# A change to a kernel

A Trainium2 kernel in Tile for eight cores. Each change is traced through the code before it is run; then its result is given, and at the end why.

## The inputs

From the reference program:

~~~python
D_MODEL = 1024
BATCH = 1
SEQ = 128
DEPTH = 2
DEC_BATCH = 1
DEC_SEQ = 256
PAST_LEN = 128
GRID_W = 64
HEAD_DIM = 64
D_ATT = D_MODEL // 2
D_CMLP = D_MODEL // 4
D_CONV = D_MODEL - D_ATT - D_CMLP
D_MIX = D_ATT + D_CMLP + D_CONV
H_ATT = D_ATT // HEAD_DIM
H_CMLP = D_CMLP // HEAD_DIM
CHUNK = 128
CONV_W = 3
NA_KH = 8
NA_KW = 16
NA_QB = 16
NA_KB = 32
D_IN = 3 * D_ATT + 2 * D_CMLP + 3 * D_CONV
D_FF = 2816
N_EXPERTS = 8
TOP_K = 2
N_MOD = 6
EPS = 1e-6
NEG_INF = -1e30
N_DENSE = (DEPTH + 1) // 2
N_MOE = DEPTH // 2
kernel_name = "hybrid_natten_gmlp_shortconv_dit_step"
_drawn_inputs = setup_float32
def setup_float32(seed: int = 0) -> dict:
    key = jax.random.key(0)
    ks = jax.random.split(key, 24)
    nrm = lambda k, shape, s: jax.random.normal(k, shape, jnp.float32) * s
    cache_shape = (DEC_BATCH, DEPTH, PAST_LEN, H_ATT, HEAD_DIM)
    return {
        'x_prompt': nrm(ks[0], (BATCH, SEQ, D_MODEL), 1.0),
        'x_sample': nrm(ks[1], (DEC_BATCH, DEC_SEQ, D_MODEL), 1.0),
        'cache_k': nrm(ks[2], cache_shape, 1.0),
        'cache_v': nrm(ks[3], cache_shape, 1.0),
        'c': nrm(ks[4], (DEC_BATCH, D_MODEL), 1.0),
        'c_ctx': nrm(ks[5], (D_MODEL,), 1.0),
        'w_ada': nrm(ks[6], (DEPTH, D_MODEL, N_MOD * D_MODEL), 0.5 * D_MODEL ** -0.5),
        'b_ada': nrm(ks[7], (DEPTH, N_MOD * D_MODEL), 0.01),
        'norm_g': 1.0 + nrm(ks[8], (DEPTH, 4, D_MODEL), 0.01),
        'w_in': nrm(ks[9], (DEPTH, D_MODEL, D_IN), D_MODEL ** -0.5),
        'w_out': nrm(ks[10], (DEPTH, D_MIX, D_MODEL), D_MIX ** -0.5),
        'rpb': nrm(ks[11], (DEPTH, H_ATT, 2 * NA_KH - 1, 2 * NA_KW - 1), 0.1),
        'g_v': 1.0 + nrm(ks[12], (DEPTH, D_CMLP), 0.01),
        'w_s': nrm(ks[13], (DEPTH, H_CMLP, CHUNK, CHUNK), CHUNK ** -0.5),
        'b_s': 1.0 + nrm(ks[14], (DEPTH, H_CMLP, CHUNK), 0.01),
        'w_conv': nrm(ks[15], (DEPTH, D_CONV, CONV_W), CONV_W ** -0.5),
        'w_ffn_gu': nrm(ks[16], (N_DENSE, D_MODEL, 2 * D_FF), D_MODEL ** -0.5),
        'w_ffn_d': nrm(ks[17], (N_DENSE, D_FF, D_MODEL), D_FF ** -0.5),
        'w_router': nrm(ks[18], (N_MOE, D_MODEL, N_EXPERTS), D_MODEL ** -0.5),
        'w_moe_gu': nrm(ks[19], (N_MOE, N_EXPERTS, D_MODEL, 2 * D_FF), D_MODEL ** -0.5),
        'w_moe_d': nrm(ks[20], (N_MOE, N_EXPERTS, D_FF, D_MODEL), D_FF ** -0.5),
    }
def setup_float32(seed=0):
    import zlib
    import numpy as np
    out = dict(_drawn_inputs(seed))
    spreads = {}
    factors = {'rpb': 200.0,
     'g_v': 141.561,
     'b_s': 200.0,
     'cache_k': 8.0,
     'cache_v': 5.527,
     'norm_g': 2.875}
    for name, (base, spread) in spreads.items():
        noise = np.random.default_rng([zlib.crc32(name.encode()), seed]).standard_normal(out[name].shape)
        drawn = base * np.exp(spread * noise) if base else spread * noise
        out[name] = __import__('jax').numpy.asarray(drawn.astype(out[name].dtype))
    for name, factor in factors.items():
        out[name] = (out[name] * factor).astype(out[name].dtype)
    return out
def setup_inputs():
    return {k: jnp.asarray(v).astype(jnp.bfloat16) for k, v in setup_float32(0).items()}
~~~

## The kernel

This version passes the check below. Parts that the changes do not touch are left out, as marked.

~~~python
import numpy as np
import ml_dtypes
import concourse.bass as bass
from concourse import mybir
BF = mybir.dt.bfloat16
F32 = mybir.dt.float32
I32 = mybir.dt.int32
ALU = mybir.AluOpType
AF = mybir.ActivationFunctionType
AX = mybir.AxisListType
GROUPS = [list(range(8))]
ALL = ("core_a", "core_b", "hbm")
PAIR = ("core_a", "core_b")
EPS = 1e-6
def input_shard_spec():
    return {
        "cache_k": (None, None, None, ALL, None),
        "cache_v": (None, None, None, ALL, None),
        "c": (None, ALL),
        "c_ctx": (ALL,),
        "w_ada": (None, ALL, None),
        "rpb": (None, ALL, None, None),
        "g_v": (None, ALL),
        "w_s": (None, PAIR, None, None),
        "b_s": (None, PAIR, None),
        "w_conv": (None, ALL, None),
        "w_ffn_d": (None, ALL, None),
        "w_moe_gu": (None, ALL, None, None),
        "w_moe_d": (None, ALL, None, None),
    }
def _window_mask():
    c = np.arange(64)
    start = np.clip(c - 8, 0, 48)
    valid = (c[None, :] >= start[:, None]) & (c[None, :] < start[:, None] + 16)
    m = np.where(valid, 0.0, -1e30).astype(np.float32)
    return np.tile(m, (2, 4)).astype(ml_dtypes.bfloat16)
def kernel(tc, ins, outs):
    nc = tc.nc
    V, S, G, T, SP = nc.vector, nc.scalar, nc.gpsimd, nc.tensor, nc.sync
    W = 384
    SYNC = mybir.DependencyInfo(mybir.DependencyClass.Sync, mybir.DependencyReason.DATA)
    ident_d = nc.inline_tensor(np.eye(128).astype(ml_dtypes.bfloat16))
    mask_d = nc.inline_tensor(_window_mask())
    tri_d = nc.inline_tensor(np.triu(np.ones((128, 128)), 1).astype(ml_dtypes.bfloat16))
    iota_d = nc.inline_tensor(np.tile(np.arange(1, W + 1), (128, 1)).astype(np.float16))
    scr = [nc.dram_tensor(f"toep{l}", [64, 7, 128], BF) for l in range(2)]
    pid = SP.partition_id()
    with (
        tc.manual_schedule(),
        tc.sbuf_pool(name="keep", bufs=1) as keep,
        tc.sbuf_pool(name="ring", bufs=18) as ring,
        tc.sbuf_pool(name="tmp", bufs=2) as tmp,
        tc.psum_pool(name="ps", bufs=8) as psum_main,
    ):
        psp = [psum_main]
        def ps(shape, dt=F32):
            n = int(np.prod(shape[1:]))
            full = psp[0].tile([128, 512 if dt == F32 else 1024], dt, name="ps", tag="ps")
            v = full[: shape[0], :n]
            if len(shape) == 3:
                v = v.rearrange("p (a b) -> p a b", a=shape[1])
            elif len(shape) == 4:
                v = v.rearrange("p (a b c) -> p a b c", a=shape[1], b=shape[2])
            return v
        def kt(shape, dt, name, tag=None):
            return keep.tile(shape, dt, name=name, tag=tag or name)
        hall = kt([128, 8, 8, 48], BF, "hall")
        rows = kt([128, 3, 1024], BF, "rows")
        grecv = kt([128, 3, 2], BF, "grecv")
        frecv = kt([128, 8, 384], BF, "frecv")
# ... lines 71 to 81 left out
        ones = wide[:, 0:128]
# ... lines 83 to 92 left out
        def table(func):
            S.activation(dmy[:, 1:2], dmy[:, 0:1], func)
        craw = kt([128, 2], BF, "craw")
        S.dma_start(out=craw[:, 0:1], in_=ins["c_ctx"][:].rearrange("(p o) -> p o", o=1))
        table(AF.Silu)
        wada = {}
        def load_ada(l, j):
            t = ring.tile([128, 2048], BF, name="w", tag="w")
            d = SP.dma_start(out=t[:], in_=ins["w_ada"][l, :, j * 2048:(j + 1) * 2048])
            wada[l, j] = t
            return d
        load_ada(0, 0)
        SP.dma_start(out=craw[:, 1:2], in_=ins["c"][0, :].rearrange("(p o) -> p o", o=1))
        csil = kt([128, 2], F32, "csil")
        S.activation(csil[:], craw[:], AF.Silu)
        ident = kt([128, 128], BF, "ident")
        stg1 = kt([96, 128], BF, "stg1", tag="stg1")
        xr = kt([128, 3, 1024], BF, "xr", tag="b0")
        SP.dma_start(out=xr[:, 0, :], in_=ins["x_prompt"][0])
        for t in range(2):
            SP.dma_start(out=xr[:, 1 + t, :], in_=ins["x_sample"][0, 128 * t:128 * t + 128, :])
        stg2 = kt([64, 128], BF, "stg2")
        SP.dma_start(out=ident[:], in_=ident_d[:, :])
        SP.dma_start(out=stg1[:], in_=ins["b_ada"][:, :].rearrange("l (n p) -> (l n) p", p=128))
        SP.dma_start(out=stg2[:], in_=ins["norm_g"][:, :, :].rearrange("l f (n p) -> (l f n) p", p=128))
        for l in range(2):
            SP.dma_start(out=pad[:, l, :, 48:79],
                         in_=ins["rpb"][l, 0:1, 4:11, :].broadcast_to([64, 7, 31]))
        def after(dma, send):
            tc.add_manual_dep(dma.ins, send, SYNC, reason="keep the DMA engines free for the exchange")
        def load_win(l, dep, mid=lambda: None):
            t = tmp.tile([128, 8, 352], BF, name="win", tag="win", bufs=1)
            w = ins["w_in"]
            offs = [(1024, 64, 256), (1792, 32, 320), (0, 64, 0), (512, 64, 64), (1536, 32, 128), (2048, 32, 160),
                    (2304, 32, 192), (2560, 32, 224)]
            for i, (src, n, dst) in enumerate(offs):
                d = SP.dma_start(out=t[:, :, dst:dst + n],
                                 in_=w[l, :, bass.ds(pid * n + src, n)].rearrange("(k p) c -> p k c", p=128))
                if i == 0 and dep:
                    after(d, dep)
                if i == 3:
                    mid()
            return t
        def load_wout(l, dep=None):
            ts = []
            w = ins["w_out"]
            for j in range(4):
                t = ring.tile([128, 2, 1024], BF, name="w", tag="w")
                d = SP.dma_start(out=t[0:64], in_=w[l, 128 * j:128 * j + 128, :].rearrange("(r p) n -> p r n", p=64))
                if j == 0 and dep:
                    after(d, dep)
                SP.dma_start(out=t[64:96], in_=w[l, 512 + 64 * j:512 + 64 * j + 64, :].rearrange("(r p) n -> p r n", p=32))
                SP.dma_start(out=t[96:128], in_=w[l, 768 + 64 * j:768 + 64 * j + 64, :].rearrange("(r p) n -> p r n", p=32))
                ts.append(t)
            return ts
        moe_w = []
        def load_moe(n, dep=None):
            for i in range(n):
                j = len(moe_w)
                if j < 22:
                    c = (j // 2) * 256 + (j % 2) * 2816
                    t = ring.tile([128, 8, 256], BF, name="w", tag="w")
                    d = SP.dma_start(out=t[:], in_=ins["w_moe_gu"][0, 0, :, c:c + 256].rearrange("(k p) c -> p k c", p=128))
                else:
                    t = ring.tile([128, 2, 1024], BF, name="w", tag="w")
                    d = SP.dma_start(out=t[:], in_=ins["w_moe_d"][0, 0, (j - 22) * 256:(j - 21) * 256, :].rearrange("(k p) n -> p k n", p=128))
                if i == 0 and dep:
                    after(d, dep)
                moe_w.append(t)
        wsr = kt([128, 2, 128], BF, "wsr")
        ckr = kt([128, 2, 64], BF, "ckr")
        cv2 = kt([128, 2, 64], BF, "cv2")
        cv = [cv2[:, l, :] for l in range(2)]
# ... lines 166 to 172 left out
        toep = [[toep2[:, l, t, :] for t in range(2)] for l in range(2)]
        tri = kt([128, 128], BF, "tri")
        iot = kt([128, W], mybir.dt.float16, "iot")
        wrr = kt([128, 8, 8], BF, "wrr")
        xo = kt([48, 1024], BF, "xo", tag="rsend")
        def load_toep(l):
            for h in range(2):
                for t in range(2):
                    src = bass.AP(scr[l], (3 - 2 * t - h) * 128 + 63, [[7 * 128 - 1, 64], [128, 4], [1, 64]])
                    SP.dma_start(out=toep2[h * 64:h * 64 + 64, l, t, :].rearrange("p (a b) -> p a b", a=4), in_=src)
        def load_params_a():
            for l in range(2):
                SP.dma_start(out=scr[l][:, :, :], in_=pad[:, l])
            SP.dma_start(out=ckr[:], in_=ins["cache_k"][0, :, :, 0, :].rearrange("l t d -> t l d"))
            SP.dma_start(out=mask[:], in_=mask_d[:, :])
        def load_params_b():
            load_toep(0)
            load_ada(0, 1)
            SP.dma_start(out=wcv[:], in_=ins["w_conv"][:, :, :].rearrange("l c j -> c l j"))
            SP.dma_start(out=wsr[:], in_=ins["w_s"][:, 0].rearrange("l p q -> p l q"))
            SP.dma_start(out=gvb2[:], in_=ins["g_v"][:, :].unsqueeze(0).broadcast_to([128, 2, 32]))
            load_ada(0, 2)
            SP.dma_start(out=cv2[:], in_=ins["cache_v"][0, :, :, 0, :].rearrange("l t d -> t l d"))
            for l in range(2):
                SP.dma_start(out=bsr2[:, l, :].rearrange("p (c q) -> p c q", c=3), in_=ins["b_s"][l, 0:1, :].unsqueeze(1).broadcast_to([1, 3, 128]))
            SP.dma_start(out=xo[0:16, :], in_=ins["x_prompt"][0, bass.ds(pid * 16, 16), :])
            SP.dma_start(out=xo[16:48, :], in_=ins["x_sample"][0, bass.ds(pid * 32, 32), :])
        def load_moe_params():
            SP.dma_start(out=tri[:], in_=tri_d[:, :])
            SP.dma_start(out=iot[:], in_=iota_d[:, :])
            SP.dma_start(out=wrr[:], in_=ins["w_router"][0].rearrange("(k p) e -> p k e", p=128))
        def warm(n):
            p = ps([128, 512])
            for _ in range(n):
                T.matmul(p, lhsT=ones, rhs=wide[:], start=True, stop=True)
        with tc.collective(replica_groups=GROUPS, shared_outs=[b[:] for b in shared], sems=24) as cc:
            semi = iter(range(24))
            def send(dst, src, pat, kind="repeat"):
                sem = cc.sems[next(semi)]
                inc = cc.remote_dma_broadcast_einops(dst, src, remote_sem=sem, **{kind: pat})
                cc.wait_inc(sem, inc, acquire=[dst])
                return cc.last_trigger.ins.name
# ... lines 215 to 219 left out
            def ada_part(l, j, msend, off):
                p = ps([128, 16, 4])
                w = wada[l, j]
                for n in range(16):
                    T.matmul(p[:, n, :], lhsT=w[:, n * 128:(n + 1) * 128], rhs=chl[:], start=True, stop=True)
                V.tensor_reduce(msend[:, off:off + 32].rearrange("p (n s) -> p n s", s=2),
                                p.rearrange("p n (h s) -> p n s h", h=2), AX.X, ALU.add)
            def ada_sum(l, i0, i1, recv):
                n = (i1 - i0) * 16
                mv = mod[l][:, i0:i1].rearrange("p i d s -> p (i d s)")
                V.tensor_reduce(mv, recv[:].rearrange("p r f -> p f r"), AX.X, ALU.add)
                bv = bT[:, l * 48 + i0 * 8:l * 48 + i1 * 8]
                V.tensor_tensor(mod[l][:, i0:i1].rearrange("p i d s -> p (i d) s"),
                                mod[l][:, i0:i1].rearrange("p i d s -> p (i d) s"),
                                bv.unsqueeze(2).broadcast_to([128, n // 2, 2]), ALU.add)
# ... lines 235 to 257 left out
            def rsqrt_mean(out, in_, scale, n):
                t = tmp.tile([128, 3], F32, name="rsm", tag="rsm")
                V.tensor_scalar(t[:in_.shape[0], :n], in_, scale, EPS, ALU.mult, ALU.add)
                G.tensor_tensor(out, t[:in_.shape[0], :n], mhalf[:in_.shape[0], :n], ALU.pow)
# ... lines 262 to 267 left out
            def gb(l, f):
                return gT[:, l, f, :].unsqueeze(2).broadcast_to([128, 8, 2])
# ... lines 270 to 275 left out
            def pxk(k):
                return pxn[k // 2][:, k % 2, :] if k < 6 else pxn[k - 3][:, 0, :]
# ... lines 278 to 295 left out
            def trans_k(l):
                p = ps([64, 128], BF)
                T.transpose(p, ckr[:, l, :], ident[:])
                V.tensor_copy(kcT[l][:], p)
            def trans_w(l):
                p = ps([128, 128], BF)
                T.transpose(p, wsr[:, l, :], ident[:])
                V.tensor_copy(wsT[l][:], p)
            def conv_diag(l):
                for j in range(3):
                    V.tensor_scalar(dw[l][:, j, :], ident[0:32, 0:32], wcf[:, l, j:j + 1], None, ALU.mult)
            def mix_params(l):
                V.scalar_tensor_tensor(Af[l][:], mod[l][:, 4], 1.0, gb(l, 2), ALU.add, ALU.mult)
                V.tensor_tensor(Gm[l][:], mod[l][:, 2], gb(l, 1), ALU.mult)
                V.tensor_tensor(Gf[l][:], mod[l][:, 5], gb(l, 3), ALU.mult)
            def split(fn):
                for s, a, b in ((0, 0, 16), (1, 16, 48)):
                    fn(s, slice(a, b))
            def mulvec(out, in_, vec):
                split(lambda s, c: V.tensor_tensor(out[:, :, c], in_[:, :, c], vec[:, :, s:s + 1].broadcast_to([128, 8, c.stop - c.start]), ALU.mult))
            def sum_sq(src):
                sq = tmp.tile([128, 8, 48], BF, name="sq", tag="sq", bufs=1)
                S.activation(sq[:], src, AF.Square)
                pc = ps([48, 1])
                for k in range(8):
                    T.matmul(pc, lhsT=sq[:, k, :], rhs=onem[:], start=k == 0, stop=k == 7)
                return pc
            def spread(pc):
                r = tmp.tile([48, 1], F32, name="rr", tag="rr")
                rsqrt_mean(r[:], pc, 1.0, 1)
                dg = tmp.tile([48, 48], F32, name="dgr", tag="dgr")
                V.tensor_scalar(dg[:], identf, r[:], None, ALU.mult)
                pr = ps([128, 48])
                T.matmul(pr, lhsT=ones_f[:], rhs=dg[:], start=True, stop=True)
                return pr.unsqueeze(1).broadcast_to([128, 8, 48])
            def residual(y, Gvec):
                pc = sum_sq(y)
                warm(3)
                yg = tmp.tile([128, 8, 48], F32, name="e0", tag="e0")
                mulvec(yg, y, Gvec)
                r = spread(pc)
                warm(4)
                V.tensor_tensor(yg[:], yg[:], r, ALU.mult)
                V.tensor_tensor(xT[:], xT[:], yg[:], ALU.add)
            def prenorm(Avec, shvec, out, nwarm=0):
                pc = sum_sq(xT[:])
                warm(3)
                xa = tmp.tile([128, 8, 48], F32, name="e0", tag="e0")
                mulvec(xa, xT, Avec)
                r = spread(pc)
                if nwarm:
                    warm(nwarm)
                V.tensor_tensor(xa[:], xa[:], r, ALU.mult)
                split(lambda s, c: V.tensor_tensor(out[:, :, c], xa[:, :, c], shvec[:, :, s:s + 1].broadcast_to([128, 8, c.stop - c.start]), ALU.add))
            def blk(ap, off, n):
                return ap[:, off:off + n].rearrange("p (r t) -> p r t", r=8)
            nat = ((0, 16, 0, 128, 1), (16, 48, 128, 256, 131))
            def mixer(l, h, win, wo, hooks):
# ... lines 354 to 368 left out
                vmT = tmp.tile([32, 384], F32, name="vmT", tag="vmT", bufs=1)
                V.tensor_copy(vmT[:], pV[64:96])
                vT = tmp.tile([64, 384], BF, name="vT", tag="vT", bufs=1)
# ... lines 372 to 379 left out
                gvm = tmp.tile([128, 3, 32], F32, name="gvm", tag="gvm")
                kT = tmp.tile([64, 384], BF, name="kT", tag="kT", bufs=1)
                qT = tmp.tile([64, 384], BF, name="qT", tag="qT", bufs=1)
# ... lines 383 to 385 left out
                sqv = tmp.tile([128, 3, 32], F32, name="sqv", tag="sqv")
# ... lines 387 to 393 left out
                uG = tmp.tile([32, 384], F32, name="uG", tag="uG", bufs=1)
                S.activation(uG[:], pB[0:32], AF.Gelu_apprx_tanh)
                table(AF.Exp)
                cgs = tmp.tile([32, 384], F32, name="cgs", tag="cgs", bufs=1)
# ... lines 398 to 401 left out
                vr = tmp.tile([128, 3, 64], BF, name="vr", tag="vr", bufs=1)
# ... lines 403 to 417 left out
                rv = tmp.tile([128, 3], F32, name="rv", tag="rv")
                gvg = tmp.tile([128, 3, 32], F32, name="gvg", tag="gvg")
                for i, (pS, nk, vals, off) in enumerate(jobs):
                    nm = tmp.tile([128, 1], F32, name="nm", tag=f"nm{i}")
                    V.tensor_reduce(nm[:], pS, AX.X, ALU.max, negate=True)
                    P.append(tmp.tile([128, nk * 128], BF, name="P", tag=f"P{i}", bufs=1))
                    sm.append(tmp.tile([128, 1], F32, name="sm", tag=f"sm{i}"))
                    S.activation(P[i][:], pS, AF.Exp, bias=nm[:], accum_out=sm[i][:])
                    if i == 0:
                        st = tmp.tile([128, 3], F32, name="st", tag="st")
# ... lines 428 to 430 left out
                vmf = tmp.tile([128, 3, 32], F32, name="vmf", tag="vmf")
                G.tensor_tensor(vmf[:], gvg[:], rv[:].unsqueeze(2).broadcast_to([128, 3, 32]), ALU.mult)
                vmh = tmp.tile([128, 3, 32], BF, name="vmh", tag="vmh")
                G.tensor_copy(vmh[:], vmf[:])
                vml = tmp.tile([128, 3, 32], BF, name="vml", tag="vml")
# ... lines 436 to 439 left out
                bgs = tmp.tile([32, 384], F32, name="bgs", tag="bgs", bufs=1)
                S.copy(bgs[:], pB[32:64])
                for i in range(3):
                    rs.append(tmp.tile([128, 1], F32, name="rs", tag=f"rs{i}"))
                    dg.append(tmp.tile([128, 128], BF, name="dg", tag=f"dg{i}", bufs=1))
# ... lines 445 to 452 left out
                for i, (pS, nk, vals, off) in enumerate(jobs):
# ... lines 454 to 456 left out
                    PT.append(tmp.tile([128, nk, 128], BF, name="PT", tag=f"PT{i}", bufs=1))
# ... lines 458 to 465 left out
                oT = tmp.tile([128, 8, 48], BF, name="oT", tag="oT", bufs=1)
# ... lines 467 to 491 left out
            def send_f(n):
                a, b = {3: (0, 4), 6: (4, 7), 7: (7, 8)}[n]
                return send(frecv[:].rearrange("p r (k t) -> p r k t", k=8)[:, :, a:b, :], fs[:, :, a:b, :], "R p S k t -> S p R k t", "rearrange")
            def reduce_f():
                pF = ps([128, 384])
                for a, b in ((0, 192), (192, 336), (336, 384)):
                    for r in range(8):
                        T.matmul(pF[:, a:b], lhsT=ident[:], rhs=frecv[:, r, a:b], start=r == 0, stop=r == 7)
                return pF.rearrange("p (k t) -> p k t", k=8)
            wts = {}
            def l0_ssr(e):
                wts["wo0"] = load_wout(0, e)
                wo0.extend(wts["wo0"])
            def l0_o(e):
# ... lines 506 to 509 left out
                for j in range(4):
                    t = ring.tile([128, 2, 704], BF, name="w", tag="w")
# ... lines 512 to 518 left out
                t = ring.tile([128, 2, 1024], BF, name="w", tag="w")
                (SP.dma_start(out=t[:], in_=ins["w_ffn_d"][0, 0:256, :].rearrange("(k p) n -> p k n", p=128)))
                wfd.append(t)
                t = ring.tile([128, 2, 1024], BF, name="w", tag="w")
# ... lines 523 to 551 left out
            aT = tmp.tile([128, 3, 384], BF, name="aTf", tag="aTf", bufs=1)
            for f in range(3):
                m = 128 if f < 2 else 96
                pg = ps([128, 8, 48])
                pu = ps([128, 8, 48])
                for k in range(8):
                    T.matmul(pg[:m], lhsT=wgu[k // 2][:, k % 2, f * 128:f * 128 + m], rhs=hall[:, :, k, :], start=k == 0, stop=k == 7)
                for k in range(8):
                    T.matmul(pu[:m], lhsT=wgu[k // 2][:, k % 2, 352 + f * 128:352 + f * 128 + m], rhs=hall[:, :, k, :], start=k == 0, stop=k == 7)
                g = tmp.tile([128, 384], F32, name="g", tag="g")
                S.activation(g[:m], pg[:m].rearrange("p a b -> p (a b)"), AF.Silu)
                V.tensor_tensor(aT[:m, f, :], g[:m], pu[:m].rearrange("p a b -> p (a b)"), ALU.mult)
            table(AF.Gelu_apprx_tanh)
            for j in range(3):
                ada_part(1, j, m2s, 32 * j)
            send(m2r[:], m2s[:], "R p f -> S p R f")
            for n in range(8):
                p = ps([128, 8, 48])
                for f in range(3):
                    m = 128 if f < 2 else 96
                    T.matmul(p, lhsT=wfd[f // 2][:m, f % 2, n * 128:(n + 1) * 128], rhs=aT[:m, f, :], start=f == 0, stop=f == 2)
                (V.tensor_copy if n % 2 else S.copy)(fs[:, :, n, :], p)
                if n in (3, 6, 7):
                    e = send_f(n)
            wo1.extend(load_wout(1, e))
            ada_sum(1, 0, 6, m2r)
            V.scalar_tensor_tensor(Am[1][:], mod[1][:, 1], 1.0, gb(1, 0), ALU.add, ALU.mult)
            mix_params(1)
            warm(9)
# ... lines 581 to 587 left out
            def l1_ssr(e):
                load_moe(5, e)
            def l1_o(e):
                load_moe(7, e)
                V.tensor_copy(wrf[:], wrr[:])
                for s_, a, b in ((0, 0, 16), (1, 16, 48)):
                    G.tensor_copy(shb[:, :, a:b], mod[1][:, 3, :, s_:s_ + 1].broadcast_to([128, 8, b - a]))
                p = ps([48, 8])
                for k in range(8):
                    T.matmul(p, lhsT=shb[:, k, :], rhs=wrf[:, k, :], start=k == 0, stop=k == 7)
                V.tensor_copy(ctab[:], p)
            mixer(1, lambda k, s: hall[:, :, k, 16:48] if s else hall[:, :, k, 0:16], win1, wo1, {"ssr": l1_ssr, "o": l1_o})
            pus = [ps([128, 512]) for i in range(3)]
            gts = [kt([128, W], F32, f"gt{i}") for i in range(3)]
            for i in range(3):
                G.memset(gts[i][:], 0.0)
                S.copy(pus[i][:, 0:W], gts[i][:])
            xa = tmp.tile([128, 8, 48], F32, name="e0", tag="e0")
            pc = sum_sq(xT[:])
            mulvec(xa, xT, Af[1])
            pL = ps([48, 8])
            for k in range(8):
                T.matmul(pL, lhsT=xa[:, k, :], rhs=wrf[:, k, :], start=k == 0, stop=k == 7)
            warm(1)
            r = tmp.tile([48, 1], F32, name="rr", tag="rr")
            rsqrt_mean(r[:], pc, 1.0, 1)
            dg = tmp.tile([48, 48], F32, name="dgr", tag="dgr")
            V.tensor_scalar(dg[:], identf, r[:], None, ALU.mult)
            pr = ps([128, 48])
            T.matmul(pr, lhsT=ones_f[:], rhs=dg[:], start=True, stop=True)
            warm(2)
            lg = tmp.tile([48, 8], F32, name="lg", tag="lg")
            V.scalar_tensor_tensor(lg[:], pL, r[:], ctab[:], ALU.mult, ALU.add)
            top = tmp.tile([48, 8], F32, name="top", tag="top")
            V.max(top[:], lg[:])
            V.tensor_tensor(xa[:], xa[:], pr.unsqueeze(1).broadcast_to([128, 8, 48]), ALU.mult)
            nm1 = tmp.tile([48, 1], F32, name="nm1", tag="nm1")
            V.tensor_scalar(nm1[:], top[:, 0:1], -1.0, None, ALU.mult)
            hb = kt([128, 8, 48], BF, "hb")
            V.tensor_tensor(hb[:], xa[:], shb[:], ALU.add)
            ex = tmp.tile([48, 8], F32, name="ex", tag="ex")
            S.activation(ex[:], lg[:], AF.Exp, bias=nm1[:])
            rsend = kt([48, 1024], BF, "rsend", tag="rsend")
            gsend = kt([48, 8, 2], BF, "gsend")
            p = ps([48, 1024], BF)
            for k in range(8):
                T.transpose(p[:, k * 128:(k + 1) * 128], hb[:, k, :], ident[:])
            sel = tmp.tile([48, 8], F32, name="sel", tag="sel")
            den = tmp.tile([48, 1], F32, name="den", tag="den")
            V.scalar_tensor_tensor(sel[:], lg[:], top[:, 1:2], ex[:], ALU.is_ge, ALU.mult, accum_out=den[:])
            V.reciprocal(den[:], den[:])
            V.tensor_scalar(gsend[:, :, 0], sel[:], den[:], None, ALU.mult)
            V.scalar_tensor_tensor(gsend[:, :, 1], sel[:], den[:], gsend[:, :, 0], ALU.mult, ALU.subtract)
            S.copy(rsend[:, 0:448], p[:, 0:448])
            V.tensor_copy(rsend[:, 448:1024], p[:, 448:1024])
            table(AF.Silu)
            warm(8)
            sem = cc.sems[next(semi)]
            inc = 0
            for b in range(3):
                inc += cc.remote_dma_broadcast_einops(grecv[:, b, :], gsend[16 * b:16 * b + 16], remote_sem=sem, rearrange="R p S f -> S (R p) f")
            cc.wait_inc(sem, inc, acquire=[grecv[:]])
            def send_rows(src):
                for b in range(3):
                    sem = cc.sems[next(semi)]
                    inc = cc.remote_dma_broadcast_einops(rows[:, b, :], src[16 * b:16 * b + 16, :], remote_sem=sem, repeat="R p f -> S (R p) f")
                    cc.wait_inc(sem, inc, acquire=[rows[:, b, :]])
            sem = cc.sems[next(semi)]
            inc = 0
            for b in range(3):
                inc += cc.remote_dma_broadcast_einops(rows[:, b, :], rsend[16 * b:16 * b + 16, :], remote_sem=sem, repeat="R p f -> S (R p) f")
            cc.wait_inc(sem, inc, acquire=[rows[:]])
            load_moe(33 - len(moe_w), cc.last_trigger.ins.name)
            for l in range(2):
                SP.dma_start(out=outs[2][0, l].rearrange("t h d -> t h d"), in_=kvr[l][:, :, 0:64])
                SP.dma_start(out=outs[3][0, l].rearrange("t h d -> t h d"), in_=kvr[l][:, :, 64:128])
            m01 = kt([128, 3], BF, "m01")
            V.tensor_scalar(m01[:], grecv[:, :, 0], 0.0, None, ALU.is_gt)
            pP = ps([128, 4])
            for b in range(3):
                T.matmul(pP[0:1, 3:4], lhsT=ones[:, 0:1], rhs=m01[:, b:b + 1], start=b == 0, stop=b == 2)
            for b in range(3):
                for c in range(b):
                    T.matmul(pP[:, b:b + 1], lhsT=ones, rhs=m01[:, c:c + 1], start=c == 0, stop=False)
                T.matmul(pP[:, b:b + 1], lhsT=tri[:], rhs=m01[:, b:b + 1], start=b == 0, stop=True)
            cnt = kt([1, 1], I32, "cnt")
            V.tensor_scalar(cnt[:], pP[0:1, 3:4], 1.0, None, ALU.max)
            q1 = kt([128, 3], F32, "q1")
            V.scalar_tensor_tensor(q1[:], pP[:, 0:3], 1.0, m01[:], ALU.add, ALU.mult)
            oneh = kt([128, 3, W], BF, "oneh", tag="b1")
            for r in range(3):
                V.tensor_scalar(oneh[:, r, :], iot[:], q1[:, r:r + 1], None, ALU.is_equal)
            wid = kt([1, 2], I32, "wid")
            for c in range(2):
                V.tensor_scalar(wid[:, c:c + 1], pP[0:1, 3:4], 128.0 * (c + 1), 383.0, ALU.is_gt, ALU.mult)
            V.tensor_scalar(wid[:], wid[:], 1.0, None, ALU.add)
            for eng in (T, S, V):
                n = eng.value_load(cnt[0:1, 0:1], min_val=1, max_val=W)
                eng.move_shape([eng.shape_register(0)], [[(1, n), (0, 1), (0, 1), (0, 1)]])
            def dy(eng, ap, reg=0):
                return ap.shape_from_register(eng.shape_register(reg))
            def copy_dy(i, out, in_):
                if i % 2:
                    V.tensor_copy(dy(V, out), dy(V, in_))
                else:
                    S.activation(dy(S, out), dy(S, in_), AF.Copy)
            he = kt([128, 8, W], BF, "he", tag="b0")
            for k in range(8):
                p = ps([128, W])
                for r in range(3):
                    T.matmul(dy(T, p), lhsT=rows[:, r, k * 128:(k + 1) * 128], rhs=dy(T, oneh[:, r, :]), start=r == 0, stop=r == 2)
                copy_dy(k, he[:, k, :], p)
            gsl = kt([128, 3], F32, "gsl")
            ohT = kt([128, 3, 384], BF, "ohT")
            def slot_maps():
                pg = ps([128, 3])
                for c in range(3):
                    for r in range(3):
                        for x in range(2):
                            T.matmul(pg[:, c:c + 1], lhsT=oneh[:, r, c * 128:(c + 1) * 128], rhs=grecv[:, r, x:x + 1],
                                     start=r == 0 and x == 0, stop=r == 2 and x == 1)
                V.tensor_copy(gsl[:], pg)
                for c in range(3):
                    p = ps([128, 384], BF)
                    for r in range(3):
                        T.transpose(p[:, r * 128:(r + 1) * 128], oneh[:, r, c * 128:(c + 1) * 128], ident[:])
                    V.tensor_copy(ohT[:, c, :], p)
            am = kt([128, 22, W], BF, "am")
            xtok = kt([48, 1024], F32, "xtok")
            for f in range(22):
                wg, wu, h2 = moe_w[f // 2 * 2], moe_w[f // 2 * 2 + 1], f % 2
                pg = ps([128, W])
                pu = pus[f % 3][:, 0:W]
                g = gts[f % 3]
                for k in range(8):
                    T.matmul(dy(T, pg), lhsT=wg[:, k, h2 * 128:(h2 + 1) * 128], rhs=dy(T, he[:, k, :]), start=k == 0, stop=k == 7)
                for k in range(8):
                    T.matmul(dy(T, pu), lhsT=wu[:, k, h2 * 128:(h2 + 1) * 128], rhs=dy(T, he[:, k, :]), start=k == 0, stop=k == 7)
                S.activation(dy(S, g[:]), dy(S, pg), AF.Silu)
                V.tensor_tensor(am[:, f, :], g[:], pu, ALU.mult)
                if f == 3:
                    slot_maps()
                if f == 5:
                    for h in range(2):
                        p = ps([48, 512])
                        for k in range(4):
                            T.matmul(p[:, k * 128:(k + 1) * 128], lhsT=xT[:, 4 * h + k, :], rhs=identF[:], start=True, stop=True)
                        V.tensor_copy(xtok[:, h * 512:h * 512 + 512], p)
                if f == 20:
                    for c in range(2):
                        n = T.value_load(wid[0:1, c:c + 1], min_val=1, max_val=W)
                        T.move_shape([T.shape_register(1 + c)], [[(1, n), (0, 1), (0, 1), (0, 1)]])
            wmd = moe_w[22:]
            fT = kt([128, 8, W], BF, "fT", tag="b1")
            fr = kt([128, 3, 1024], BF, "fr", tag="b2")
            def down(n):
                p = ps([128, W])
                for f in range(22):
                    T.matmul(dy(T, p), lhsT=wmd[f // 2][:, f % 2, n * 128:(n + 1) * 128], rhs=dy(T, am[:, f, :]), start=f == 0, stop=f == 21)
                S.activation(dy(S, fT[:, n, :]), dy(S, p), AF.Copy)
            def to_slots(n):
                p = ps([128, 3, 128], BF)
                for c in range(3):
                    T.transpose(p[:, c, :], fT[:, n, c * 128:(c + 1) * 128], ident[:])
                V.tensor_tensor(fr[:, :, n * 128:(n + 1) * 128], p, gsl[:].unsqueeze(2).broadcast_to([128, 3, 128]), ALU.mult)
            def to_tokens(n):
                p = ps([128, 384])
                T.matmul(p, lhsT=fr[:, 0, n * 128:(n + 1) * 128], rhs=ohT[:, 0, :], start=True, stop=False)
                for c in (1, 2):
                    T.matmul(dy(T, p, c), lhsT=fr[:, c, n * 128:(n + 1) * 128], rhs=dy(T, ohT[:, c, :], c), start=False, stop=c == 2)
                S.activation(fs[:, :, n, :].rearrange("p s (b t) -> p s b t", b=3), p.rearrange("p (b s t) -> p s b t", b=3, s=8), AF.Copy)
                if n in (3, 6, 7):
                    send_f(n)
            for n in range(8):
                down(n)
                if n:
                    to_slots(n - 1)
                if n > 1:
# ... lines 766 to 774 left out
            for k in range(8):
                T.transpose(p[:, k * 128:(k + 1) * 128], yb[:, k, :], ident[:])
            r = tmp.tile([48, 1], F32, name="rr", tag="rr")
            rsqrt_mean(r[:], pc, 1.0, 1)
            osend = kt([48, 1024], BF, "osend", tag="rsend")
            V.scalar_tensor_tensor(osend[:], p, r[:], xtok[:], ALU.mult, ALU.add)
            send_rows(osend)
            SP.dma_start(out=outs[0][0], in_=rows[:, 0, :])
            for b in range(2):
                (S if b else SP).dma_start(out=outs[1][0].rearrange("(r b t) d -> b r t d", r=8, b=2)[b], in_=rows[:, b + 1, :])
~~~

## The check

Each version is built for the chip and then run in the instruction-level simulator with its race detector on. The run must end, and the outputs must be finite and agree with the reference within bounds. A version can fail by a data race, a semaphore race, a deadlock, NaN or inf, wrong values, a read of memory that it has not written, or a refusal by the build. The simulator fills memory that was never written with NaN and refuses most reads of bytes that still belong to an earlier tile. Tile gives a tile its slot at its first write; tiles of one tag take their slots in the order in which the code first writes them, while other ready work may be reordered; a deadlock over slots is found when the kernel is built.

## Change 1, to the kernel above

~~~diff
--- before.py
+++ after.py
@@ -25,8 +25,7 @@
         "b_s": (None, PAIR, None),
         "w_conv": (None, ALL, None),
         "w_ffn_d": (None, ALL, None),
-        "w_moe_gu": (None, ALL, None, None),
-        "w_moe_d": (None, ALL, None, None),
+        "w_moe_d": (None, None, "core_a", None),
     }
 def _window_mask():
     c = np.arange(64)
@@ -146,19 +145,46 @@
                 ts.append(t)
             return ts
         moe_w = []
+        ex_id = (pid % 4, 7 - pid % 4)
+        fcol = (pid // 4) * 1408
         def load_moe(n, dep=None):
+            gu, wd = ins["w_moe_gu"], ins["w_moe_d"]
             for i in range(n):
                 j = len(moe_w)
                 if j < 22:
-                    c = (j // 2) * 256 + (j % 2) * 2816
+                    e, i2 = j // 11, j % 11
+                    x = bass.ds(ex_id[e], 1)
                     t = ring.tile([128, 8, 256], BF, name="w", tag="w")
-                    d = SP.dma_start(out=t[:], in_=ins["w_moe_gu"][0, 0, :, c:c + 256].rearrange("(k p) c -> p k c", p=128))
+                    if i2 < 10:
+                        parts = [(0, (i2 // 2) * 256 + (i2 % 2) * 2816, 256)]
+                    else:
+                        parts = [(0, 1280, 128), (128, 1280 + 2816, 128)]
+                    for o, c, m in parts:
+                        d = SP.dma_start(out=t[:, :, o:o + m],
+                                         in_=gu[0, x, :, bass.ds(fcol + c, m)].rearrange("e (k p) c -> p (e k) c", p=128))
+                        if i == 0 and dep and o == 0:
+                            after(d, dep)
                 else:
                     t = ring.tile([128, 2, 1024], BF, name="w", tag="w")
-                    d = SP.dma_start(out=t[:], in_=ins["w_moe_d"][0, 0, (j - 22) * 256:(j - 21) * 256, :].rearrange("(k p) n -> p k n", p=128))
-                if i == 0 and dep:
-                    after(d, dep)
+                    j -= 22
+                    if j < 10:
+                        e, r = j // 5, (j % 5) * 256
+                        parts = [(slice(0, 2), e, r, 256)]
+                    else:
+                        parts = [(slice(e, e + 1), e, 1280, 128) for e in range(2)]
+                    for k, e, r, m in parts:
+                        d = SP.dma_start(out=t[:, k, :], in_=wd[0, bass.ds(ex_id[e], 1), r:r + m, :].rearrange("e (k p) n -> p (e k) n", p=128))
+                        if i == 0 and dep:
+                            after(d, dep)
                 moe_w.append(t)
+        def w_up(e, f):
+            if f == 10:
+                t = moe_w[e * 11 + 10]
+                return t[:, :, 0:128], t[:, :, 128:256]
+            b, h = e * 11 + f // 2 * 2, (f % 2) * 128
+            return moe_w[b][:, :, h:h + 128], moe_w[b + 1][:, :, h:h + 128]
+        def w_down(e, f):
+            return moe_w[32][:, e, :] if f == 10 else moe_w[22 + e * 5 + f // 2][:, f % 2, :]
         wsr = kt([128, 2, 128], BF, "wsr")
         ckr = kt([128, 2, 64], BF, "ckr")
         cv2 = kt([128, 2, 64], BF, "cv2")
@@ -589,7 +615,9 @@
                 load_moe(5, e)
             def l1_o(e):
                 load_moe(7, e)
-                V.tensor_copy(wrf[:], wrr[:])
+                V.tensor_copy(wrf[:, :, 0:4], wrr[:, :, 0:4])
+                for j in range(4):
+                    V.tensor_copy(wrf[:, :, 4 + j:5 + j], wrr[:, :, 7 - j:8 - j])
                 for s_, a, b in ((0, 0, 16), (1, 16, 48)):
                     G.tensor_copy(shb[:, :, a:b], mod[1][:, 3, :, s_:s_ + 1].broadcast_to([128, 8, b - a]))
                 p = ps([48, 8])
@@ -636,8 +664,8 @@
             den = tmp.tile([48, 1], F32, name="den", tag="den")
             V.scalar_tensor_tensor(sel[:], lg[:], top[:, 1:2], ex[:], ALU.is_ge, ALU.mult, accum_out=den[:])
             V.reciprocal(den[:], den[:])
-            V.tensor_scalar(gsend[:, :, 0], sel[:], den[:], None, ALU.mult)
-            V.scalar_tensor_tensor(gsend[:, :, 1], sel[:], den[:], gsend[:, :, 0], ALU.mult, ALU.subtract)
+            for a in range(2):
+                V.tensor_scalar(gsend[:, 4 * a:4 * a + 4, :], sel[:].rearrange("p (e i) -> p i e", e=2), den[:], None, ALU.mult)
             S.copy(rsend[:, 0:448], p[:, 0:448])
             V.tensor_copy(rsend[:, 448:1024], p[:, 448:1024])
             table(AF.Silu)
@@ -661,105 +689,126 @@
             for l in range(2):
                 SP.dma_start(out=outs[2][0, l].rearrange("t h d -> t h d"), in_=kvr[l][:, :, 0:64])
                 SP.dma_start(out=outs[3][0, l].rearrange("t h d -> t h d"), in_=kvr[l][:, :, 64:128])
-            m01 = kt([128, 3], BF, "m01")
-            V.tensor_scalar(m01[:], grecv[:, :, 0], 0.0, None, ALU.is_gt)
-            pP = ps([128, 4])
+            m01 = kt([128, 3, 2], BF, "m01")
+            V.tensor_scalar(m01[:], grecv[:], 0.0, None, ALU.is_gt)
+            pP = ps([128, 4, 2])
             for b in range(3):
-                T.matmul(pP[0:1, 3:4], lhsT=ones[:, 0:1], rhs=m01[:, b:b + 1], start=b == 0, stop=b == 2)
+                T.matmul(pP[0:1, 3, :], lhsT=ones[:, 0:1], rhs=m01[:, b, :], start=b == 0, stop=b == 2)
             for b in range(3):
                 for c in range(b):
-                    T.matmul(pP[:, b:b + 1], lhsT=ones, rhs=m01[:, c:c + 1], start=c == 0, stop=False)
-                T.matmul(pP[:, b:b + 1], lhsT=tri[:], rhs=m01[:, b:b + 1], start=b == 0, stop=True)
-            cnt = kt([1, 1], I32, "cnt")
-            V.tensor_scalar(cnt[:], pP[0:1, 3:4], 1.0, None, ALU.max)
-            q1 = kt([128, 3], F32, "q1")
-            V.scalar_tensor_tensor(q1[:], pP[:, 0:3], 1.0, m01[:], ALU.add, ALU.mult)
-            oneh = kt([128, 3, W], BF, "oneh", tag="b1")
-            for r in range(3):
-                V.tensor_scalar(oneh[:, r, :], iot[:], q1[:, r:r + 1], None, ALU.is_equal)
-            wid = kt([1, 2], I32, "wid")
+                    T.matmul(pP[:, b, :], lhsT=ones, rhs=m01[:, c, :], start=c == 0, stop=False)
+                T.matmul(pP[:, b, :], lhsT=tri[:], rhs=m01[:, b, :], start=b == 0, stop=True)
+            cnt = kt([1, 2], I32, "cnt")
+            V.tensor_scalar(cnt[:], pP[0:1, 3, :], 1.0, None, ALU.max)
+            q1 = kt([128, 3, 2], F32, "q1")
+            V.scalar_tensor_tensor(q1[:], pP[:, 0:3, :], 1.0, m01[:], ALU.add, ALU.mult)
+            oneh = kt([128, 2, 3, W], BF, "oneh", tag="b1")
+            for e in range(2):
+                for r in range(3):
+                    V.tensor_scalar(oneh[:, e, r, :], iot[:], q1[:, r, e:e + 1], None, ALU.is_equal)
+                if e == 0:
+                    for eng in (T, S, V):
+                        for x in range(2):
+                            n = eng.value_load(cnt[0:1, x:x + 1], min_val=1, max_val=W)
+                            eng.move_shape([eng.shape_register(x)], [[(1, n), (0, 1), (0, 1), (0, 1)]])
+            def dy(eng, ap, reg):
+                return ap.shape_from_register(eng.shape_register(reg))
+            def copy_dy(i, out, in_, reg):
+                if i % 2:
+                    V.tensor_copy(dy(V, out, reg), dy(V, in_, reg))
+                else:
+                    S.activation(dy(S, out, reg), dy(S, in_, reg), AF.Copy)
+            he = [kt([128, 8, W], BF, f"he{e}", tag=("b0", "b2")[e]) for e in range(2)]
+            for e in range(2):
+                for k in range(8):
+                    p = ps([128, W])
+                    for r in range(3):
+                        T.matmul(dy(T, p, e), lhsT=rows[:, r, k * 128:(k + 1) * 128], rhs=dy(T, oneh[:, e, r, :], e), start=r == 0, stop=r == 2)
+                    copy_dy(k, he[e][:, k, :], p, e)
+            cf = kt([1, 4], F32, "cf")
+            wid = kt([1, 8], I32, "wid")
+            V.tensor_copy(cf[:, 0:2], pP[0:1, 3, :])
+            V.tensor_reduce(cf[:, 2:3], cf[:, 0:2], AX.X, ALU.max)
             for c in range(2):
-                V.tensor_scalar(wid[:, c:c + 1], pP[0:1, 3:4], 128.0 * (c + 1), 383.0, ALU.is_gt, ALU.mult)
+                V.tensor_scalar(wid[:, 2 * c:2 * c + 2], cf[:, 0:2], 128.0 * (c + 1), 383.0, ALU.is_gt, ALU.mult)
+                for i, m in enumerate((127.0, 255.0)):
+                    V.tensor_scalar(wid[:, 4 + 2 * i + c:5 + 2 * i + c], cf[:, 2:3], 128.0 * (c + 1), m, ALU.is_gt, ALU.mult)
             V.tensor_scalar(wid[:], wid[:], 1.0, None, ALU.add)
-            for eng in (T, S, V):
-                n = eng.value_load(cnt[0:1, 0:1], min_val=1, max_val=W)
-                eng.move_shape([eng.shape_register(0)], [[(1, n), (0, 1), (0, 1), (0, 1)]])
-            def dy(eng, ap, reg=0):
-                return ap.shape_from_register(eng.shape_register(reg))
-            def copy_dy(i, out, in_):
-                if i % 2:
-                    V.tensor_copy(dy(V, out), dy(V, in_))
-                else:
-                    S.activation(dy(S, out), dy(S, in_), AF.Copy)
-            he = kt([128, 8, W], BF, "he", tag="b0")
-            for k in range(8):
-                p = ps([128, W])
+            ohT = tmp.tile([128, 2, 3, 384], BF, name="ohT", tag="win", bufs=1)
+            gf = kt([128, 3, 2], F32, "gf")
+            def slot_map(e):
+                V.tensor_copy(gf[:, :, e], grecv[:, :, e])
                 for r in range(3):
-                    T.matmul(dy(T, p), lhsT=rows[:, r, k * 128:(k + 1) * 128], rhs=dy(T, oneh[:, r, :]), start=r == 0, stop=r == 2)
-                copy_dy(k, he[:, k, :], p)
-            gsl = kt([128, 3], F32, "gsl")
-            ohT = kt([128, 3, 384], BF, "ohT")
-            def slot_maps():
-                pg = ps([128, 3])
-                for c in range(3):
-                    for r in range(3):
-                        for x in range(2):
-                            T.matmul(pg[:, c:c + 1], lhsT=oneh[:, r, c * 128:(c + 1) * 128], rhs=grecv[:, r, x:x + 1],
-                                     start=r == 0 and x == 0, stop=r == 2 and x == 1)
-                V.tensor_copy(gsl[:], pg)
+                    V.tensor_scalar(oneh[:, e, r, :], oneh[:, e, r, :], gf[:, r, e:e + 1], None, ALU.mult)
                 for c in range(3):
                     p = ps([128, 384], BF)
                     for r in range(3):
-                        T.transpose(p[:, r * 128:(r + 1) * 128], oneh[:, r, c * 128:(c + 1) * 128], ident[:])
-                    V.tensor_copy(ohT[:, c, :], p)
+                        T.transpose(p[:, r * 128:(r + 1) * 128], oneh[:, e, r, c * 128:(c + 1) * 128], ident[:])
+                    V.tensor_copy(ohT[:, e, c, :], p)
             am = kt([128, 22, W], BF, "am")
             xtok = kt([48, 1024], F32, "xtok")
-            for f in range(22):
-                wg, wu, h2 = moe_w[f // 2 * 2], moe_w[f // 2 * 2 + 1], f % 2
-                pg = ps([128, W])
-                pu = pus[f % 3][:, 0:W]
-                g = gts[f % 3]
-                for k in range(8):
-                    T.matmul(dy(T, pg), lhsT=wg[:, k, h2 * 128:(h2 + 1) * 128], rhs=dy(T, he[:, k, :]), start=k == 0, stop=k == 7)
-                for k in range(8):
-                    T.matmul(dy(T, pu), lhsT=wu[:, k, h2 * 128:(h2 + 1) * 128], rhs=dy(T, he[:, k, :]), start=k == 0, stop=k == 7)
-                S.activation(dy(S, g[:]), dy(S, pg), AF.Silu)
-                V.tensor_tensor(am[:, f, :], g[:], pu, ALU.mult)
-                if f == 3:
-                    slot_maps()
-                if f == 5:
-                    for h in range(2):
-                        p = ps([48, 512])
-                        for k in range(4):
-                            T.matmul(p[:, k * 128:(k + 1) * 128], lhsT=xT[:, 4 * h + k, :], rhs=identF[:], start=True, stop=True)
-                        V.tensor_copy(xtok[:, h * 512:h * 512 + 512], p)
-                if f == 20:
-                    for c in range(2):
-                        n = T.value_load(wid[0:1, c:c + 1], min_val=1, max_val=W)
-                        T.move_shape([T.shape_register(1 + c)], [[(1, n), (0, 1), (0, 1), (0, 1)]])
-            wmd = moe_w[22:]
-            fT = kt([128, 8, W], BF, "fT", tag="b1")
-            fr = kt([128, 3, 1024], BF, "fr", tag="b2")
-            def down(n):
+            for e in range(2):
+                for f in range(11):
+                    wg, wu = w_up(e, f)
+                    i = e * 11 + f
+                    pg = ps([128, W])
+                    pu = pus[i % 3][:, 0:W]
+                    g = gts[i % 3]
+                    for k in range(8):
+                        T.matmul(dy(T, pg, e), lhsT=wg[:, k, :], rhs=dy(T, he[e][:, k, :], e), start=k == 0, stop=k == 7)
+                    for k in range(8):
+                        T.matmul(dy(T, pu, e), lhsT=wu[:, k, :], rhs=dy(T, he[e][:, k, :], e), start=k == 0, stop=k == 7)
+                    S.activation(dy(S, g[:], e), dy(S, pg, e), AF.Silu)
+                    V.tensor_tensor(am[:, i, :], g[:], pu, ALU.mult)
+                    if i in (3, 6):
+                        slot_map(i // 6)
+                    if i == 9:
+                        for h in range(2):
+                            p = ps([48, 512])
+                            for k in range(4):
+                                T.matmul(p[:, k * 128:(k + 1) * 128], lhsT=xT[:, 4 * h + k, :], rhs=identF[:], start=True, stop=True)
+                            V.tensor_copy(xtok[:, h * 512:h * 512 + 512], p)
+                    if i == 17:
+                        for c in range(6):
+                            n = T.value_load(wid[0:1, c:c + 1], min_val=1, max_val=W)
+                            T.move_shape([T.shape_register(2 + c)], [[(1, n), (0, 1), (0, 1), (0, 1)]])
+                        for c in range(2):
+                            n = S.value_load(wid[0:1, 6 + c:7 + c], min_val=1, max_val=W)
+                            S.move_shape([S.shape_register(8 + c)], [[(1, n), (0, 1), (0, 1), (0, 1)]])
+            fT = [kt([128, 8, W], BF, "fT0", tag="b0"), tmp.tile([128, 3, W], BF, name="fT1", tag="aTf", bufs=1)]
+            fr = kt([128, 3, 6, 128], BF, "fr", tag="b2")
+            def down(e, n):
                 p = ps([128, W])
-                for f in range(22):
-                    T.matmul(dy(T, p), lhsT=wmd[f // 2][:, f % 2, n * 128:(n + 1) * 128], rhs=dy(T, am[:, f, :]), start=f == 0, stop=f == 21)
-                S.activation(dy(S, fT[:, n, :]), dy(S, p), AF.Copy)
+                for f in range(11):
+                    T.matmul(dy(T, p, e), lhsT=w_down(e, f)[:, n * 128:(n + 1) * 128], rhs=dy(T, am[:, e * 11 + f, :], e), start=f == 0, stop=f == 10)
+                copy_dy(0 if e else n, fT[e][:, n % 3 if e else n, :], p, e)
             def to_slots(n):
-                p = ps([128, 3, 128], BF)
-                for c in range(3):
-                    T.transpose(p[:, c, :], fT[:, n, c * 128:(c + 1) * 128], ident[:])
-                V.tensor_tensor(fr[:, :, n * 128:(n + 1) * 128], p, gsl[:].unsqueeze(2).broadcast_to([128, 3, 128]), ALU.mult)
+                src = (fT[0][:, n, :], fT[1][:, n % 3, :])
+                pa = ps([128, 2, 128])
+                pb = ps([128, 4, 128])
+                for e in range(2):
+                    T.matmul(pa[:, e, :], lhsT=src[e][:, 0:128], rhs=ident[:], start=True, stop=True)
+                for c in (1, 2):
+                    for e in range(2):
+                        T.matmul(dy(T, pb[:, 2 * c - 2 + e, :], 5 + c), lhsT=src[e][:, c * 128:c * 128 + 128], rhs=dy(T, ident[:], 5 + c), start=True, stop=True)
+                V.tensor_copy(fr[:, n % 3, 0:2, :], pa)
+                for c in (1, 2):
+                    S.activation(dy(S, fr[:, n % 3, 2 * c:2 * c + 2, :].rearrange("p a b -> p (a b)"), 7 + c),
+                                 dy(S, pb[:, 2 * c - 2:2 * c, :].rearrange("p a b -> p (a b)"), 7 + c), AF.Copy)
             def to_tokens(n):
                 p = ps([128, 384])
-                T.matmul(p, lhsT=fr[:, 0, n * 128:(n + 1) * 128], rhs=ohT[:, 0, :], start=True, stop=False)
+                for e in range(2):
+                    T.matmul(p, lhsT=fr[:, n % 3, e, :], rhs=ohT[:, e, 0, :], start=e == 0, stop=False)
                 for c in (1, 2):
-                    T.matmul(dy(T, p, c), lhsT=fr[:, c, n * 128:(n + 1) * 128], rhs=dy(T, ohT[:, c, :], c), start=False, stop=c == 2)
+                    for e in range(2):
+                        T.matmul(dy(T, p, 2 * c + e), lhsT=fr[:, n % 3, 2 * c + e, :], rhs=dy(T, ohT[:, e, c, :], 2 * c + e), start=False, stop=c == 2 and e == 1)
                 S.activation(fs[:, :, n, :].rearrange("p s (b t) -> p s b t", b=3), p.rearrange("p (b s t) -> p s b t", b=3, s=8), AF.Copy)
                 if n in (3, 6, 7):
                     send_f(n)
             for n in range(8):
-                down(n)
+                down(0, n)
+            for n in range(8):
+                down(1, n)
                 if n:
                     to_slots(n - 1)
                 if n > 1:
~~~

### Trace

1. Hunks in order.
- Shard spec: `w_moe_gu` becomes replicated; `w_moe_d` is split on its F axis over `core_a`.
- `load_moe`: experts `pid % 4` and `7 - pid % 4`, half of F each, 33 tiles of ring tag `w`; `w_up` and `w_down` index them.
- `wrf`: the second half of the expert columns is reversed.
- `gsend`: holds two experts' gates instead of a high/low pair.
- Routing: `m01`, `q1`, `cnt` and `oneh` gain an expert axis. `he` is two tiles on `b0` and `b2`; `wid` has 8 entries.
- `ohT` moves to tmp tag `win`. `slot_map` scales the one-hot by the gate.
- Up loop: 2 x 11 trips. `fT` is `b0` plus tmp tag `aTf`; `fr` is three rotating blocks on `b2`; `down`, `to_slots` and `to_tokens` use registers 0..9.

2. Do the weight indices stay inside the tensors? For pid 7, `fcol` is 1408. The last up piece starts at 1408+1280+2816 = 5504 and ends at 5632 = 2*2816. The down shard has 1408 rows, and the last piece is `r` = 1280..1408. If `core_a` is the major axis, the shard is `pid // 4`, which agrees with `fcol`. `PAIR` then gives four shards of two neighbouring cores. The slices are in range.

3. Does the tile numbering agree? For e=1, j=11..20 gives i2=0..9, and j=21 gives the split tile, read by `moe_w[e * 11 + 10]`. Down tiles 22..26 are e=0 and 27..31 are e=1. Tile 32 has `t[:, 0:1, :]` for e=0 and `t[:, 1:2, :]` for e=1, which is what `moe_w[32][:, e, :]` reads. The count is 22+10+1 = 33, as before.

4. Can the ring of 18 deadlock? Tile 18 needs one earlier slot, and tile 0 is last read at i=1. Tile 32, needed by `down(0, 0)`, needs about tile 14 released, which e=1 does at f=3, before any down matmul. Tiles 22..32 together are 11. No cycle appears. The SP transfers after these loads feed no expert matmul.

5. Do gates reach the right core? Column 4+j of `wrf` is expert 7-j. `sel` viewed as `p i e` puts columns i and 4+i into `gsend[:, 4a+i, :]`. Core 4a+i loads experts i and 7-i. `ctab` and `pL` use the same `wrf`, so the order is consistent. Dropping the low part of the gate costs one bf16 rounding, which is small.

6. Registers and widths. T, S and V each load `cnt` into registers 0 and 1. `wid[2c+e]` is 384 or 1, by count of e against 128(c+1); T puts it in register 2+2c+e. `to_tokens` with c=1 uses registers 2 and 3, and with c=2 uses 4 and 5: right. `wid[4:6]` is 128 or 1 in registers 6 and 7, read as `5 + c`. `wid[6:8]` is 256 or 1 in S registers 8 and 9, read as `7 + c`. These match.

7. Are PSUM tiles fully valid where read? `pus` and `gts` were zeroed at full width, so `V.tensor_tensor(am[:, i, :], g[:], pu, ALU.mult)` reads finite old values past the count. `pa` is written whole. `pb` is written 128 or 1 wide per expert, and S reads 256 or 1: covered. The three `pus` banks leave five of eight; `pP` stays live until `cf`, leaving four to rotate. `pa`, `pb`, the down tile and the token tile are four of the later five.

8. Space: `ohT` is 2*3*384*2 = 4608 bytes in a `win` slot of 8*352*2 = 5632. `oneh` is 4608 bytes against the old 6144 on `b1`. `fT1` is 2304 bytes, exactly the size of `aT`. `he[1]` needs 6144 on `b2`, equal to the old `fr`. The slots hold them. The earlier tenants of `b2` are in omitted lines, so their last reads cannot be inspected.

9. Which bytes of `fT` are written before they are read? `down(e, n)` ends with `copy_dy`, which writes only the first count(e) columns. `to_slots` then reads `lhsT=src[e][:, 0:128]` at full static width. With a count of 96, columns 96..127 are whatever the memory held. Their contents must be finite, because the matmul multiplies them by identity zeros, and the resulting slot rows are then multiplied by zeros of `ohT`. Zero times NaN stays NaN.

10. For `fT[0]` on `b0`: `xr` is [128, 3, 1024], 3072 elements, written on all 128 partitions by three DMAs. That covers all 8*384 = 3072 elements of `fT0`, and `he[0]` only overwrote part. The leftovers are finite.

11. For `fT[1]` on `aTf`: the earlier tenant is `aT`, [128, 3, 384]. Its writes are `V.tensor_tensor(aT[:m, f, :], ...)` with `m = 128 if f < 2 else 96`. Block f=2 was written on partitions 0..95 only, and partitions 96..127 of that block have no writer in the printed code. Its FFN readers take `aT[:m, f, :]`, so the gap never mattered. No other printed tile has tag `aTf`.

12. Follow n=2. `down(1, 2)` writes `fT[1][:, 2, 0:n1]` on all partitions. `to_slots(2)` reads `fT[1][:, 2, 0:128]`. If n1 is below 128, columns n1..127 on partitions 96..127 were never written, so the simulator's NaN fill is there. Blocks 0 and 1 were fully written by `aT`, so n=0 and n=1 are clean; n=2 and n=5 are affected.

13. Is n1 below 128 on some core? There are 384 tokens with two experts each, 768 assignments over 8 experts, averaging 96. Avoiding it would need all of experts 4..7 to take at least 128 each, 512 of 768. Nothing printed forces that. At least one core almost surely has n1 below 128.

14. Follow the value. In `pa[:, 1, :]`, row m is the sum over p of `lhsT[p, m]` times `ident[p, j]`. For m >= n1 every j includes NaN terms, so the whole row is NaN. `V.tensor_copy(fr[:, 2, 0:2, :], pa)` copies it. In `to_tokens(2)` the contraction over slots includes rows n1..127 against zero entries of `ohT`, so every token of the 128 features is NaN. `S.activation(fs[:, :, n, :]...)` stores it, and `send_f(3)` carries it to the reduction on every core and on to the output.

15. Does the same apply to `fr`? When the maximum count is at most 128, S writes one column of blocks 2 and 4. `to_tokens` reads all 128 columns as `lhsT`, with one moving column. The remainder is old `b2` content beneath the partly written `he[1]`. Its finiteness depends on omitted lines. This is a second possible source, but not the deciding one.

16. Could ownership refuse the read instead? The unmodified kernel already reads register-width-written `fT` at full static width over `oneh`'s slot and passes. The same pattern on `aTf` should therefore be accepted, and the fill value itself is what shows.

17. Weighing: indices, gates, registers, ring order and slot sizes hold. The fault is partitions 96..127 of block 2 of `aTf`, multiplied by zero on any core whose second expert has fewer than 128 tokens. The forecast is NaN, first produced at `to_slots(2)`. A report as an unwritten read is the weaker alternative.

Verdict before the run: it produces NaN or inf (chance of passing: 8 in 100).

### Result

The version read memory that it had not written, or went out of bounds.

~~~text
concourse.bass_interp.WorkerFailure: Worker process crashed during simulation: 1 (exit code 1), 2 (exit code 1), 3 (exit code 1), 4 (exit code 1), 5 (exit code 1), 6 (exit code 1), 7 (exit code 1), 8 (exit code 1)
Worker 1 raised RuntimeError: Attempt to read data for sbuf tensor fT0_2367 (id: 268) accessed memory that's potentially conflicting with
- xr_150 (line 65, id: 30)
(The other workers' errors are in this exception's `raised`, and on stderr.)
~~~

## Trying a fix

The message says that a read of `fT0` touched bytes still belonging to `xr`, both on tag `b0`. `xr` filled 3*1024 columns; `he[0]` and then `fT[0]` wrote only count(0) columns of each 384-column block through `copy_dy`. `to_slots` reads `src[e][:, 0:128]` statically, so with fewer than 128 tokens the remaining columns are still `xr`'s. Step 10 took finite leftovers as enough, and step 16 wrongly carried the old `b1` placement over to this slot. The change set it off. `fT[1]` on `aTf` has the same gap, and so has `fr`, where S may write one column of a 256-column pair that `to_tokens` reads whole. Each tile must own finite bytes throughout; zeroing at allocation supplies this while keeping the short register widths.

~~~diff
--- before.py
+++ after.py
@@ -778,4 +778,6 @@
             fT = [kt([128, 8, W], BF, "fT0", tag="b0"), tmp.tile([128, 3, W], BF, name="fT1", tag="aTf", bufs=1)]
             fr = kt([128, 3, 6, 128], BF, "fr", tag="b2")
+            for z in (fT[0], fT[1], fr):
+                G.memset(z[:], 0.0)
             def down(e, n):
                 p = ps([128, W])
~~~

The memsets are the first writes of the three tiles, so every later full-width read meets bytes of its own tile, zero or finite. They wait for the last reads of `he[0]`, `aT` and `he[1]`, all earlier in program order, so no slot cycle appears, and no space is added. Zero columns meet zero rows of `ohT`. The remaining risk is a value error hidden so far, such as bf16 gate rounding or the `core_a` shard order. Chance of passing: 83 in 100.

The patched version passed the check.

The run confirms that zeroing removes the refusal; it was not run on a chip. This cures the fault. The `fT[1]` and `fr` memsets had no run alone. `copy_dy` now also waits for Pool's zeroing.

"with fewer than 128 tokens" is too narrow: for c=1 and 2 the reads reach column 383. "Each tile must own finite bytes": narrower reads would also do. Step 16 spoke of `aTf`, not "this slot".

## Why change 1 failed

The check states the rule: most reads of bytes that still belong to an earlier tile are refused, whatever their values. Before the change `fT` shared `b1` with `oneh`; what protected its full-width reads there is not shown.

For the named pair only the checker objects, by the code: leftover input rows are finite and meet zero rows of `ohT`. Without the memsets, a chip with stale NaN in `fT[1]` could be harmed.

The trace in hindsight. The forecast missed: NaN was expected, and the simulator refused the read. Step 9 found the real mechanism, narrow writes followed by full-width reads, and step 10 reached the right tile and the right earlier tenant, but it tested finiteness and not ownership. Step 12's "n=0 and n=1 are clean" holds for NaN only: by the check's rule, the tails of those blocks that `copy_dy` leaves unwritten still belong to `aT`.

Step 16 draws a false inference: "The same pattern on `aTf` should therefore be accepted". A full-width read on `b0` by `T.matmul` was refused, and the pass over `oneh` was with `T.transpose`, so that pass does not show that such a read is accepted; `aTf` itself was not reached. Step 17 is false in turn: it placed the deciding fault in block 2 of `aTf` and ranked a refused read below NaN.

The NaN of steps 11 to 14 stays unconfirmed: `to_slots(0)` comes before `to_slots(2)`. Step 15's doubt about `fr` rested on left-out lines. The patched version has neither, since it zeroes both tiles.

To carry over. When a tile is written through a shape register and read at full width, check which tile last wrote the remaining bytes of its slot. Finite leftovers multiplied by zero do not satisfy an ownership check.
